# A change to a kernel

A Trainium2 kernel in raw Bass. Each change is traced through the code before it is run; then its result is given, and at the end why.

## The inputs

From the reference program:

~~~python
D_MODEL = 1024
BATCH = 1
SEQ = 256
DEPTH = 2
GRID_W = 64
CTX_LEN = 256
N_HEADS = 8
N_KV_HEADS = 2
HEAD_DIM = 128
Q_PER_KV = N_HEADS // N_KV_HEADS
ROPE_THETA = 10000.0
Q_BLOCK = 128
GLA_HEADS = 4
GLA_DK = D_MODEL // 2 // GLA_HEADS
GLA_DV = D_MODEL // GLA_HEADS
GLA_RANK = 16
GLA_TAU = 16.0
GLA_CHUNK = 64
CONV_CH = D_MODEL
CONV_WIDTH = 31
D_FF = -(-8 * D_MODEL // (3 * 256)) * 256
ALPHA = (2.0 * DEPTH) ** 0.25
BETA = (8.0 * DEPTH) ** -0.25
NORM_EPS = 1e-6
ATT_Q = N_HEADS * HEAD_DIM
ATT_KV = N_KV_HEADS * HEAD_DIM
GLA_K = GLA_HEADS * GLA_DK
GLA_V = GLA_HEADS * GLA_DV
N_BRANCH = 3
MEM_SPLITS = (ATT_KV, ATT_KV, GLA_K, GLA_V, 2 * GLA_RANK)
REST_SPLITS = (ATT_Q, GLA_K, GLA_V, 2 * CONV_CH, N_BRANCH * D_MODEL)
MEM_COLS = sum(MEM_SPLITS)
IN_COLS = MEM_COLS + sum(REST_SPLITS)
HEAD_DIM_2 = 64
FOX_HEADS = 4
NSA_HEADS = 8
NSA_KV_GROUPS = 2
DIL_HEADS = 4
MIX_WIDTH = (FOX_HEADS + NSA_HEADS + DIL_HEADS) * HEAD_DIM_2
ROPE_THETA_2 = 500000.0
def setup_inputs(seed=0):
    out = dict(first_inputs(seed))
    for name, value in second_inputs(seed + 1).items():
        if name != "x":
            out[name + "_2"] = value
    return out
def setup_inputs(seed=0):
    import zlib
    import numpy as np
    out = dict(_drawn_inputs(seed))
    spreads = {}
    factors = {'ctx': 3.836,
     'c_ctx': 3.323,
     'b_ada': 3.673,
     'q_norm': 39.428,
     'k_norm': 42.207,
     'gla_w_a2': 8.0,
     'gla_b_a': 5.391,
     'gla_norm': 60.843,
     'conv_b_dw': 8.0,
     'conv_ln_g': 31.841,
     'conv_ln_b': 28.435,
     'b_nsa_gate_2': 8.0,
     'cmp_pos_k_2': 4.086,
     'conv_b_2': 4.732}
    for name, (base, spread) in spreads.items():
        noise = np.random.default_rng([zlib.crc32(name.encode()), seed]).standard_normal(out[name].shape)
        drawn = base * np.exp(spread * noise) if base else spread * noise
        out[name] = jnp.asarray(drawn.astype(out[name].dtype))
    for name, factor in factors.items():
        out[name] = (out[name] * factor).astype(out[name].dtype)
    return out
~~~

## The kernel

This version passes the check below. Parts that the changes do not touch are left out, as marked.

~~~python
from contextlib import ExitStack
import numpy as np
import concourse.bass as bass
from concourse import mybir
ALU = mybir.AluOpType
ACT = mybir.ActivationFunctionType
AXX = mybir.AxisListType.X
F32 = mybir.dt.float32
F32R = mybir.dt.float32r
BF16 = mybir.dt.bfloat16
I32 = mybir.dt.int32
P = 128
DEPTH = 2
EPS = 1e-6
ALPHA = (2.0 * DEPTH) ** 0.25
NSLOT = 6
NFF = 22
# ... lines 18 to 32 left out
NCOL = _at
class Engine:
# ... lines 35 to 38 left out
    def wait(self, *tokens):
        for t in tokens:
            if t is None:
                continue
            if isinstance(t, list):
                self.wait(*t)
                continue
            sem, value = t
            if self.seen.get(id(sem), 0) < value:
                self.seen[id(sem)] = value
                self.queue.append(lambda e, sem=sem, value=value: e.wait_ge(sem, value))
    def do(self, make, *tokens):
        self.wait(*tokens)
        self.count += 1
        self.queue.append(lambda e: make(e).then_inc(self.sem, 1))
# ... lines 54 to 57 left out
    def dma(self, out, in_, sem, *tokens):
        self.wait(*tokens)
        self.queue.append(lambda e: e.dma_start(out, in_).then_inc(sem, 16))
    def at(self, place, instructions):
        self.early.append((place, instructions))
    def whole(self):
        found, at = [], 0
        for place, instructions in self.early:
            found += self.queue[at:place] + instructions
            at = place
        return found + self.queue[at:]
    def now(self):
        return (self.sem, self.count)
class Bank:
    def __init__(self, ap):
        self.ap, self.free = ap, None
# ... lines 74 to 78 left out
def program(nc, A, out):
    with ExitStack() as ctx:
        def sb(name, shape, dt=F32):
            return ctx.enter_context(nc.sbuf_tensor(name, shape, dt))
        def sem(name):
            return ctx.enter_context(nc.semaphore(name))
# ... lines 85 to 91 left out
        def placed(name, shape):
            at = (nc.sbuf_base + 31) // 32 * 32
            return sb(name, shape), at
        def over(name, shape, at):
            return nc.alloc_sbuf_tensor_at(name, shape, F32R, offset=at)
        XT = sb("XT", [P, 8, 512])
        HT, at_ht = placed("HT", [P, 8, 512])
        MG, at_mg = placed("MG", [P, 8, 512])
        MGF = MG[:, :, :].rearrange("p a b -> p (a b)")
        RING, at_ring = placed("RING", [P, NSLOT, 1024])
        AR, at_ar = placed("AR", [P, 20480])
        CM = sb("CM", [P, 8, P])
        Z, at_z = placed("Z", [P, 7168])
        CG = Z[:, 0:5120]
        LGX = Z[:, 5120:7168].rearrange("p (k n) -> p k n", k=4)
# ... lines 107 to 112 stand in the diff
        WH0 = over("WH0", [P, 3, 1024], at_mg)
# ... lines 114 to 120 stand in the diff
        CVW = sb("CVW", [P, 248])
        SM = sb("SM", [P, 320])
        ROWS = sb("ROWS", [2, 1024])
        RS, at_rs = placed("RS", [P, 3, 512])
        RSR = over("RSR", [P, 3, 512], at_rs)
        banks = [Bank(ctx.enter_context(nc.psum_tensor(f"PS{i}", [P, 512], F32))) for i in range(8)]
        turn = [0]
        in_turn = [6]
        def ps():
            b = banks[turn[0] % in_turn[0]]
            turn[0] += 1
            return b
        ONES, M1024, M256, M128, IDENT, R1, R2, ZERO = (CM[:, i, :] for i in range(8))
        def mm(out_, lhsT, rhs, start, stop, *tokens):
            pe.quiet(lambda e: e.matmul(out_, lhsT, rhs, start=start, stop=stop), *tokens)
        def mmt(out_, lhsT, rhs, start, stop, *tokens):
            return pe.do(lambda e: e.matmul(out_, lhsT, rhs, start=start, stop=stop), *tokens)
        def transpose(out_, in_, n, *tokens):
            return pe.do(lambda e: e.transpose(out_, in_, IDENT[0:n, 0:n]), *tokens)
        def tt(eng, out_, a, b, op, *tokens):
            return eng.do(lambda e: e.tensor_tensor(out_, a, b, op), *tokens)
        def ts(eng, out_, a, s1, s2, op0, op1, *tokens):
            if op1 is None:
                return eng.do(lambda e: e.tensor_scalar(out_, a, s1, None, op0), *tokens)
            return eng.do(lambda e: e.tensor_scalar(out_, a, s1, s2, op0, op1), *tokens)
        def stt(out_, a, s, b, op0, op1, *tokens):
            return dve.do(lambda e: e.scalar_tensor_tensor(out=out_, in0=a, scalar=s, in1=b, op0=op0, op1=op1),
                          *tokens)
        def copy(out_, a, *tokens):
            return dve.do(lambda e: e.tensor_copy(out_, a), *tokens)
# ... lines 151 to 154 left out
        def af(out_, a, f, *tokens, bias=0.0, scale=1.0, total=None):
            if total is not None:
                return act.do(lambda e: e.activation(out_, a, f, bias=bias, scale=scale, accum_out=total), *tokens)
            return act.do(lambda e: e.activation(out_, a, f, bias=bias, scale=scale), *tokens)
        def fence(hold_pe=True):
            now = [e.now() for e in (pe, dve, act, pool) if e.count]
            for e in (pe, dve, act, pool):
                if e is not pe or hold_pe:
                    e.wait(now)
            return now
        def col(name, l, i=0, rows=P):
            c = COL_AT[name, l] + i
            return COL[0:rows, c:c + 1]
# ... lines 168 to 174 left out
        def load(src, width=1024):
# ... lines 176 to 181 left out
        def blocks(name, l, ct, kt_total=8):
            n = (kt_total + 7) // 8
            found = []
# ... lines 185 to 189 left out
        side = [None]
        def beside(n):
            for _ in range(n if side[0] is not None else 0):
                if next(side[0], 0) == 0:
                    side[0] = None
                    break
# ... lines 196 to 198 left out
        def split_phase(ring):
            uppers.update(ring=ring, n=ring.shape[1], floor=len(act.queue), marks=[], free={}, first=split_at[0])
        def split(slot, t, width):
# ... lines 202 to 209 left out
            act.at(place, wait + [lambda e: e.activation(ring[:, j, 0:width], RING[:, slot, 0:width], ACT.Copy)
                                  .then_inc(s_wh, 1)])
            pool.wait((s_wh, n + 1))
            pool.queue.append(lambda e: e.tensor_tensor(RINGL[:, slot, 0:width], RING[:, slot, 0:width],
                                                        ring[:, j, 0:width], ALU.subtract).then_inc(s_wl, 1))
            return j, (s_wl, n + 1)
        def project(name, l, ct, src, cols, kt_total=8, width=P, after=None):
            b = ps()
            n = cols.stop - cols.start
            pe.wait(b.free, after)
            for i, t, k0, k in blocks(name, l, ct, kt_total):
                if isinstance(src, (tuple, list)):
                    u, t = split(i, t, k * P)
                    w_up, w_lo = uppers["ring"][:, u, :], RINGL[:, i, :]
                    pe.wait(t)
                    for j in range(k):
                        kt = k0 + j
                        pe.wait(src[2][kt])
                        c = slice(j * P, j * P + width)
                        o = b.ap[0:width, 0:n]
                        mm(o, w_up[:, c], src[0](kt, cols), kt == 0, False)
                        mm(o, w_up[:, c], src[1](kt, cols), False, False)
                        (mmt if j == k - 1 else mm)(o, w_lo[:, c], src[0](kt, cols), False, kt == kt_total - 1)
                    uppers["free"][u] = pe.now()
                else:
                    pe.wait(t)
                    for j in range(k):
                        kt = k0 + j
                        (mmt if j == k - 1 else mm)(
                            b.ap[0:width, 0:n], RING[:, i, j * P:j * P + width], src[:, kt, cols],
                            kt == 0, kt == kt_total - 1)
                used_up(i)
            return b, pe.now()
        def project_tok(name, l, g, tiles, width, per, emit, src=None):
            bs = [ps() for _ in tiles]
            pe.wait([b.free for b in bs])
            for q in range(8 // per):
# ... lines 247 to 251 left out
                for b, tile in zip(bs, tiles):
                    for j in range(per):
# ... lines 254 to 256 left out
                        last = mmt if j == per - 1 else mm
# ... lines 258 to 270 left out
        def of(t, at=0, n=512):
            if len(t.shape) == 3:
                return lambda k, c: t[:, k, c]
            return lambda k, c: t[:, at + n * k + c.start:at + n * k + c.stop]
        def among(*tiles):
            return lambda k, c: tiles[k][:, c]
        def part(full, upper, lower, k, cols, *tokens):
            t = act.do(lambda e: e.activation(upper(k, cols), full(k, cols), ACT.Copy), *tokens)
            return dve.do(lambda e: e.tensor_tensor(lower(k, cols), full(k, cols), upper(k, cols), ALU.subtract), t)
        def parts(full, upper, lower, cols, *tokens):
            return upper, lower, [part(full, upper, lower, k, cols, *tokens) for k in range(8)]
# ... lines 282 to 295 left out
        def reload(dst, src, *tokens):
            late.append((sem(f"s_late{len(late)}"), 16))
            sp_place[0] = len(act.queue)
            sp.dma(dst, src, late[-1][0], *tokens)
            return late[-1]
        XA, CA = slice(0, 256), slice(256, 512)
        BOTH = slice(0, 512)
# ... lines 303 to 306 left out
        def over_features(src, nk, mean, n, *tokens):
            b = ps()
            pe.wait(b.free, *tokens)
            for kt in range(nk):
                (mmt if kt == nk - 1 else mm)(b.ap[:, 0:n], mean, src(kt), kt == 0, kt == nk - 1)
            return b, pe.now()
        def rstd_of(b, t, n, i, *tokens):
            r = RS[:, i, 0:n]
            b.free = af(r, b.ap[:, 0:n], ACT.Sqrt, t, dve.now(), *tokens, bias=COL[:, NCOL:NCOL + 1])
            return r, recip(r, r, b.free)
        def center_scale(src, dst, sq, cols, t_in):
            n = cols.stop - cols.start
            b, t = over_features(lambda k: src[:, k, cols], 8, M1024, n, t_in)
            fill(1)
            b2 = ps()
            pe.wait(b2.free)
            for h in range(2):
                ks = slice(4 * h, 4 * h + 4)
                t1 = tt(dve, dst[:, ks, cols], src[:, ks, cols], bc(b.ap[:, 0:n], 1, 4), ALU.subtract, t)
                t2 = af(sq[:, ks, 0:n], dst[:, ks, cols], ACT.Square, t1)
                pe.wait(t2)
                for k in range(4 * h, 4 * h + 4):
                    (mmt if k % 4 == 3 else mm)(b2.ap[:, 0:n], M1024, sq[:, k, 0:n], k == 0, k == 7)
            b.free = t1
            t3 = pe.now()
            fill(1)
            r, t3 = rstd_of(b2, t3, n, 0)
            out_t = []
            for h in range(2):
# ... lines 336 to 350 stand in the diff
            for k in range(8):
                af(XT[:, k, cols], XT[:, k, cols], ACT.Identity, ts_[k // 4],
                   bias=col(b, l, k), scale=col(g, l, k))
            return act.now()
        def residual(l, name, ct, src, cols, kt_total, gate, tmp, after):
            n = cols.stop - cols.start
            b, t = project(name, l, ct, src, cols, kt_total, after=after)
            for s, c in ((0, XA), (1, CA)):
                if c.start < cols.stop:
                    w = slice(c.start - cols.start, c.stop - cols.start)
                    t1 = af(tmp[:, w], b.ap[:, w], ACT.Copy, t, dve.now(),
                            scale=MOD[:, l, 8 * gate + ct, s:s + 1])
            b.free = t1
            return stt(XT[:, ct, cols], XT[:, ct, cols], ALPHA, tmp[:, 0:n], ALU.mult, ALU.add, t1)
# ... lines 365 to 416 left out
        def view(a, n, m, src=None):
            return (AR if src is None else src)[:, a:a + n * m].rearrange("p (k n) -> p k n", k=n)
        OG = view(0, 8, 512)
        QG = view(4096, 4, 512)
        KG = view(6144, 4, 512)
        VG = view(8192, 4, 1024)
        LGS = [LGX, view(12288, 4, 512)]
        ST = view(14336, 8, 256)
        KGT = view(16384, 2, 512)
        GLRT = AR[:, 17408:17920]
        XE = view(17920, 8, 128)
        QSTB = [view(18944, 2, 256), view(3584, 2, 256, MGF)]
        ATB = [view(19456 + 512 * i, 2, 256) for i in range(2)]
        EX = [view(1792 * i, 14, 128, MGF) for i in range(2)]
        KW = view(0, 4, 512, MGF)
# ... lines 432 to 445 stand in the diff
                    b.free = af(dst, b.ap[:, 0:dst.shape[-1]], ACT.Copy, t, scale=scale)
                return f
            b = ps()
            pe.wait(b.free)
            i, t = load(A["w_glr"][l], 256)
            H = hp[0]
            u, t = split(i, t, 256)
            pe.wait(t, H[2])
            for kt in range(8):
                w = slice(kt * 32, kt * 32 + 32)
                mm(b.ap[0:32, :], uppers["ring"][:, u, w], H[0](kt, BOTH), kt == 0, False)
                mm(b.ap[0:32, :], uppers["ring"][:, u, w], H[1](kt, BOTH), False, False)
                (mmt if kt == 7 else mm)(b.ap[0:32, :], RINGL[:, i, w], H[0](kt, BOTH), False, kt == 7)
# ... lines 459 to 479 left out
        def gla_gates(seq, t_in):
            LG = LGS[seq]
            for tile in range(2):
                for d in range(2):
# ... lines 484 to 487 left out
                    t1 = af(GT, b.ap[:, :], ACT.Abs, t, dve.now())
# ... lines 489 to 491 left out
        def gla_states():
            LG = LGS[1]
            for d in range(2):
                for tile in range(2):
# ... lines 496 to 498 left out
                    if far:
                        mmt(b.ap[:, :], ONES, LG[:, 2 * (1 - tile) + d, :], False, True)
                    w = KW[:, 2 * d + tile, :]
                    b.free = af(w, b.ap[:, :], ACT.Exp, pe.now(), scale=1.0 / 16)
                    tt(dve, w, w, KGT[:, tile, :], ALU.mult, act.now())
            fill(2)
            for h in range(4):
                b = ps()
                pe.wait(b.free, dve.now())
                for d in range(2):
                    for tile in range(2):
                        mmt(b.ap[:, d * 256:d * 256 + 256], KW[:, 2 * d + tile, h * P:h * P + P],
                            VG[:, 2 + tile, h * 256:h * 256 + 256], tile == 0, tile == 1)
                b.free = af(ST[:, 2 * h:2 * h + 2, :], b.ap[:, :].rearrange("p (d n) -> p d n", d=2),
                            ACT.Copy, pe.now())
# ... lines 514 to 531 stand in the diff
                t0 = copy(SM[:, 32:33], XE[:, 0, 127:128], tx)
                t0 = copy(SM[:, 33:34], XE[:, 5, 0:1], tx)
                for tile in range(2):
                    q = QG[:, h, c0 + tile * P:c0 + tile * P + P]
                    k = KG[:, h, c0 + tile * P:c0 + tile * P + P]
                    tt(dve, XE[:, 4 * tile:4 * tile + 2, :], XE[:, 4 * tile:4 * tile + 2, :], bc(q, 1, 2),
                       ALU.mult, t0)
                    tt(dve, XE[:, 4 * tile + 2:4 * tile + 4, :], XE[:, 4 * tile + 2:4 * tile + 4, :],
                       bc(k, 1, 2), ALU.mult, t0)
                t_xe = dve.now()
                if states:
                    copy(QST[:, 0, 0:128], XE[:, 0, :], t_xe, qst_free[h % 2])
                    copy(QST[:, 1, 128:256], XE[:, 5, :])
                    ts(dve, QST[:, 0, 128:256], XE[:, 4, :], SM[:, 32:33], None, ALU.mult, None)
                    ts(dve, QST[:, 1, 0:128], XE[:, 1, :], SM[:, 33:34], None, ALU.mult, None)
                t_cross[0] = dve.now()
            def cross(h):
                at = ATB[h % 2]
                b = ps()
                mm(b.ap[:, 0:128], XE[:, 2, :], XE[:, 4, :], True, True, b.free, t_cross[0])
                xe_free[0] = mmt(b.ap[:, 128:256], XE[:, 7, :], XE[:, 1, :], True, True)
                copy(at[:, 0, 128:256], b.ap[:, 0:128], pe.now(), at_free[h % 2])
                b.free = copy(at[:, 1, 0:128], b.ap[:, 128:256])
            def levels(u):
                h, tile = u // 2, u % 2
                if tile == 0:
                    weights(h)
# ... lines 559 to 577 stand in the diff
                    cross(h)
                at = ATB[h % 2]
                q = QG[:, h, c0 + tile * P:c0 + tile * P + P]
                k = KG[:, h, c0 + tile * P:c0 + tile * P + P]
                ex = EX[tile]
                b1, b2 = ps(), ps()
                pe.wait(b1.free, b2.free, gram_in[tile])
                for n in range(4):
                    (mmt if n == 3 else mm)(b1.ap[:, n * P:n * P + P], ex[:, 7 + n, :], ex[:, n, :], True, True)
                for n in range(4, 7):
                    mm(b2.ap[:, (n - 4) * P:(n - 3) * P], ex[:, 7 + n, :], ex[:, n, :], True, True)
                t = mmt(b2.ap[:, 384:512], k, q, True, True)
                ex_free[tile] = t
                dst = at[:, tile, tile * P:tile * P + P]
# ... lines 592 to 600 left out
            def values(h):
                at = ATB[h % 2]
# ... lines 603 to 617 left out
            def norm(h):
# ... lines 619 to 633 left out
        def att_projections(l, qcols):
# ... lines 635 to 645 left out
            def norm(i):
# ... lines 647 to 664 left out
        def attend(q0, k0, nk):
            n = nk * P
            MXC, NMC, DEN, REC = (SM[:, 64 + 16 * i:80 + 16 * i] for i in range(4))
            done = {}
            t_in = [dve.now(), act.now()]
            def weigh(u):
# ... lines 671 to 678 left out
                b.free = t = af(pq, b.ap[:, 0:n], ACT.Exp, t, done.get(("turned", u - 5)),
                                bias=NMC[:, c], scale=SCALE1, total=DEN[:, c])
                done["exp", u] = t
            def scale(u):
# ... lines 683 to 710 left out
        def merge(l, cols, branch, name, src):
            n = cols.stop
            tmp = [AR[:, 17408 + 512 * i:17408 + 512 * i + n] for i in range(2)]
            t_in = [dve.now(), act.now()]
# ... lines 715 to 727 left out
        def gla_gated(l, cols, qt_free):
            toks = []
# ... lines 730 to 739 left out
        YP = AR[:, 8192:12768].rearrange("p (k s n) -> p k s n", k=8, s=2)
        ZC = view(12800, 8, 512)
        CSQ = view(8192, 8, 512)
        def glu(l, cols, qp):
# ... lines 744 to 750 left out
            t0 = dve.do(lambda e: e.memset(YP[:, :, :, 271:286], 0.0))
# ... lines 752 to 764 left out
        def taps(l, cols):
            ns = cols.stop // 256
            last = {}
# ... lines 768 to 778 left out
        def conv_norm(l, cols):
            n = cols.stop
            t_in = dve.now()
# ... lines 782 to 784 left out
            for k in range(0, 8, 2):
                ks = slice(k, k + 2)
# ... lines 787 to 792 left out
            for k in range(8):
                t1 = tt(dve, ZC[:, k, cols], ZC[:, k, cols], r, ALU.mult, tr)
                t1 = af(ZC[:, k, cols], ZC[:, k, cols], ACT.Silu, t1,
                        bias=col("conv_ln_b", l, k), scale=col("conv_ln_g", l, k))
                cp[2].append(part(of(ZC), *cp[0:2], k, cols, t1, t))
                if k % 4 == 3:
                    yield
        cp = [of(ARR, 8192), of(ARR, 12800), []]
        FF = view(0, NFF, 512)
        def ffn(l, cols):
            n = cols.stop
            tmp = [AR[:, 12288 + 512 * i:12288 + 512 * i + n] for i in range(3)]
            used = [dve.now()] * 3
            free = [ARR[:, 11264 + 512 * i:11776 + 512 * i] for i in (0, 1, 5, 6, 7, 8, 9, 12, 13, 14, 15, 16, 17)]
            free += [MGR[:, k, :] for k in range(8)] + [RSR[:, 1, :]]
            ffp = among(*free), of(ARR), []
            for j in range(NFF):
                bg, tg = project("w_ff_gate", l, j, hp[0], cols)
# ... lines 811 to 816 stand in the diff
            ffp[2].append(part(of(FF), *ffp[0:2], NFF - 1, cols, ff_t))
# ... lines 818 to 823 stand in the diff
        fill_all()
# ... lines 825 to 839 stand in the diff
                tt(pool, HT[:, k, :], ARR[:, 512 * k:512 * k + 512], HTR[:, k, :], ALU.add, t)
            fence(False)
            pe.wait(dve.now())
            for e in (pe, dve):
                e.wait(t_cg)
            gla_states()
            fence()
            if not last:
                gla_outputs(l, 1, False)
                fence()
            fill(1)
            gla_outputs(l, 0, True)
            fence(False)
            split_phase(WH1)
# ... lines 854 to 871 left out
            beside(1000)
            cp[2] = []
            side[0] = conv_norm(l, cols)
            merge(l, cols, 1, "w_gla_o", op)
            beside(1000)
            fill_all()
            merge(l, cols, 2, "w_conv_o", cp)
            fence()
            mp = parts(of(MG), of(HTR), of(MGR), cols)
            for ct in range(8):
                residual(l, "w_out", ct, mp, cols, 8, 2, AR[:, 16384 + 512 * (ct % 2):16896 + 512 * (ct % 2)], None)
            fence()
            if not last:
# ... lines 885 to 902 stand in the diff
        VX = AR[:, 4096:5632].rearrange("p (t h n) -> p t h n", t=2, h=6)
        TK = AR[:, 7168:8192].rearrange("p (a g n) -> p a g n", a=2, g=2)
        XW = AR[:, 8192:9152].rearrange("p (a k g n) -> p a k g n", a=2, k=16, g=2)
        HID = AR[:, 9152:9272].rearrange("p (a j n) -> p a j n", a=2, j=2)
        KCMP = AR[:, 9280:9296]
        VC = AR[0:15, 9296:9424]
        W2 = AR[:, 9600:9984].rearrange("p (j n) -> p j n", j=2)
        MIX = view(10240, 8, 256)
        PB = [AR[:, 12288 + 384 * i:12672 + 384 * i] for i in range(4)]
        PQ = [AR[:, 13824 + 384 * i:14208 + 384 * i] for i in range(4)]
        GQ = AR[:, 15360:15408].rearrange("p (t n) -> p t n", t=2)
        PC = AR[:, 15424:15664].rearrange("p (u q n) -> p u q n", u=8, q=2)
        PCT = AR[0:15, 15872:17920].rearrange("p (u n) -> p u n", u=8)
        TB = [AR[:, 17920 + 512 * i:18432 + 512 * i] for i in range(4)]
        CT8 = AR[0:4, 20224:20480]
        CNT = CG[:, 0:384]
# ... lines 919 to 925 stand in the diff
        IDB, MQ = CBF[:, 0:128], CBF[:, 128:512]
        DQ, CQM = CBF[:, 512:896], CBF[:, 896:1024]
# ... lines 928 to 963 stand in the diff
            done = {}
            def raw(i):
                b, t = project("w_in2", l, i, hp[0], X)
                b.free = done[i] = qk_t[i] = af(QK[:, i, :], b.ap[:, 0:256], ACT.Copy, t)
            def rotate(i):
# ... lines 969 to 971 left out
                b = ps()
                t = mmt(b.ap[:, 0:256], R2, dst, True, True, b.free, done[i])
                tmp = TB[i % 2][:, 0:256]
                b.free = tt(dve, tmp, b.ap[:, 0:256], ROPE[:, 1, :], ALU.mult, t, dve.now())
                t = tt(dve, dst, dst, ROPE[:, 0, :], ALU.mult)
                qk_t[i] = tt(dve, dst, dst, tmp, ALU.add, t)
# ... lines 978 to 991 left out
            lf = LFT[:, 2]
# ... lines 993 to 1060 left out
        def attention2(compressing):
            done = {}
            def weigh(u):
# ... lines 1064 to 1074 left out
                parts = ((0, slice(0, 128)), (1, slice(128, 384)))
# ... lines 1076 to 1078 left out
                for qt, w in parts:
                    b.free = t = af(pq[:, w], b.ap[:, w], ACT.Exp, t, done.get(("turned", u - 4)),
                                    bias=NMX[:, u, qt:qt + 1], scale=SCALE2, total=DN[:, u, qt:qt + 1])
# ... lines 1082 to 1087 left out
            def scale(u):
                kind, par, q, k, v, o, br, _ = UNITS[u]
                pq = PQ[u % 4]
                parts = ((0, slice(0, 128)), (1, slice(128, 384)))
# ... lines 1092 to 1147 left out
            def compressed_over():
                t = t_pc[0]
                for i in range(4):
# ... lines 1151 to 1155 left out
                    b.free = t_cmp[0] = af(PCT[:, 2 * i:2 * i + 2, :],
                                           b.ap[0:15, :].rearrange("p (u n) -> p u n", u=2), ACT.Copy, pe.now())
            in_turn[0] = 6
            steps = [weigh, scale, lambda u: None, turn_over, values]
            for i in range(24 + len(steps) - 1):
                if i in (1, 3):
                    next(compressing, None)
                if i == 5:
                    compressed()
                if i == 8:
                    compressed_over()
                for n, f in enumerate(steps):
# ... lines 1168 to 1181 stand in the diff
            fp = of(ARR, 5632, 256), of(ARR, 0, 256), []
            def one(j):
                b, t = project("w_up", l, j, hp[0], X)
                tp = TB[(j // NFF + 2 * (j % NFF)) % 4][:, 0:256]
                w = [CVW[:, 44 * n + j:44 * n + j + 1] for n in range(3)]
                t = af(tp, b.ap[:, 0:256], ACT.Identity, t, ts_.get((j % NFF) - 2), t_cv[0],
                       bias=col("conv_b_2", l, j), scale=w[2])
                t = stt(tp[:, 1:256], b.ap[:, 0:255], w[1], tp[:, 1:256], ALU.mult, ALU.add, t)
                b.free = stt(tp[:, 2:256], b.ap[:, 0:254], w[0], tp[:, 2:256], ALU.mult, ALU.add, t)
                return tp, b.free
            for j in range(NFF):
                ta, t1 = one(j)
                tb, t2 = one(j + NFF)
                t1 = af(ta, ta, ACT.Silu, t1)
                if j:
# ... lines 1197 to 1228 stand in the diff
        sp.wait([(slot_sem[i], 16 * slot_uses[i]) for i in range(NSLOT)])
        block = ctx.enter_context(nc.Block())
        def run(queue, e):
            for f in queue.whole():
                f(e)
# ... lines 1234 to 1248 left out
def shape_constants():
# ... lines 1250 to 1265 left out
    cg = np.zeros((128, 5120), f)
# ... lines 1267 to 1282 left out
    pos = np.arange(256)
    inv = (np.float32(10000.0) ** (-np.arange(0, 64, 2, dtype=f) / f(64))).astype(f)
    ang = np.concatenate([(pos // 64).astype(f)[:, None] * inv, (pos % 64).astype(f)[:, None] * inv], 1)
    rope1 = np.stack([np.repeat(np.cos(ang).T, 2, 0), np.repeat(np.sin(ang).T, 2, 0)], 1).astype(f)
    return cm, cg, rope1
def shape_constants_2():
    f = np.float32
    i = np.arange(128)
# ... lines 1291 to 1294 left out
    def count(o):
        ok = o >= 0
        return (ok & (o <= 128)).astype(f) + (ok & (o % 4 == 0)) + (ok & (o % 16 == 0))
    parts = ((0, 0), (128, 0), (128, 128))
    for n, (q0, k0) in enumerate(parts):
        c[:, 128 * n:128 * n + 128] = count(off(k0, q0)).T
    ends = np.arange(15) * 16 + 31
    seen = ends[:, None] <= np.arange(256)[None, :]
# ... lines 1303 to 1310 stand in the diff
        b[:, 128 + 128 * n:256 + 128 * n] = np.where(off(k0, q0).T >= 0, 0.0, MASKED)
        b[:, 512 + 128 * n:640 + 128 * n] = np.where(count(off(k0, q0)).T > 0, 0.0, MASKED)
    for u in range(4):
        for qt in range(2):
            a = 896 + 32 * u + 16 * qt
            b[:, a:a + 15] = np.where(seen[:, 128 * qt:128 * qt + 128].T, 0.0, MASKED)
    c[:, 2560:3072] = (b.view(np.uint32) >> 16).astype(np.uint16).view(f)
# ... lines 1318 to 1328 left out
    n, k, c = w.shape
    return np.ascontiguousarray(w.reshape(n, 8, 128, c).transpose(0, 2, 1, 3)).reshape(n, 128, 8 * c)
def columns(v):
    return v.reshape(-1, 128).T
def arrange(inp):
# ... lines 1334 to 1341 stand in the diff
    a["w_ada"] = by_tokens(inp["w_ada"], 512, 2)
    w = inp["w_in"]
    cut = lambda lo, n: w[:, :, lo:lo + n]
    a["w_k"] = by_features(cut(0, 256))
    a["w_v"] = by_tokens(cut(256, 256), 256, 4)
    a["w_kg"] = by_features(cut(512, 512))
# ... lines 1348 to 1367 left out
    kc, vc, ks, vs, kw, vw = kv
# ... lines 1369 to 1377 left out
    cg2 = shape_constants_2()
# ... lines 1379 to 1405 left out
~~~

## The check

Each version is built for the chip and then run in the instruction-level simulator with its race detector on. The run must end, and the outputs must be finite and agree with the reference within bounds. A version can fail by a data race, a semaphore race, a deadlock, NaN or inf, wrong values, a read of memory that it has not written, or a refusal by the build. The simulator fills memory that was never written with NaN and refuses most reads of bytes that still belong to an earlier tile.

## Change 1, to the kernel above

~~~diff
--- before.py
+++ after.py
@@ -107,6 +107,7 @@
         RINGL = over("RINGL", [P, NSLOT, 1024], at_ring)
         HTR = over("HTR", [P, 8, 512], at_ht)
         HTH = over("HTH", [P, 8, 512], at_z)
+        ZR = over("ZR", [P, 7168], at_z)
         WH1 = over("WH1", [P, 3, 1024], at_z + 4 * 4096)
         MGR = over("MGR", [P, 8, 512], at_mg)
         HTH2 = over("HTH2", [P, 8, 256], at_z + 4 * 3072)
@@ -114,7 +115,7 @@
         WH2 = over("WH2", [P, 4, 1024], at_mg)
         ARR = over("ARR", [P, 20480], at_ar)
         ROPE = sb("ROPE", [P, 2, 256])
-        COL = sb("COL", [P, NCOL + 1])
+        COL = sb("COL", [P, NCOL + 2])
         MOD = sb("MOD", [P, 2, 48, 2])
         WA, at_wa = placed("WA", [P, 2, 512])
         WAR = over("WAR", [P, 2, 512], at_wa)
@@ -336,15 +337,17 @@
                 ks = slice(4 * h, 4 * h + 4)
                 out_t.append(tt(dve, dst[:, ks, cols], dst[:, ks, cols], bc(r, 1, 4), ALU.mult, t3))
             return out_t
-        def modulate(l, cols, shift, scale, t_in):
+        def modulate(l, cols, shift, scale, upper):
             sq = AR[:, 0:4096].rearrange("p (k n) -> p k n", k=8)
-            ts_ = center_scale(XT, HT, sq, cols, t_in)
+            ts_ = center_scale(XT, HT, sq, cols, None)
+            toks = []
             for k in range(8):
                 for s, c in ((0, XA), (1, CA)):
                     if c.start >= cols.start and c.stop <= cols.stop:
-                        af(HT[:, k, c], HT[:, k, c], ACT.Identity, ts_[k // 4],
-                           bias=MOD[:, l, 8 * shift + k, s:s + 1], scale=MOD[:, l, 8 * scale + k, s:s + 1])
-            return act.now()
+                        t = af(HT[:, k, c], HT[:, k, c], ACT.Identity, ts_[k // 4],
+                               bias=MOD[:, l, 8 * shift + k, s:s + 1], scale=MOD[:, l, 8 * scale + k, s:s + 1])
+                toks.append(part(of(HT), upper, of(HTR), k, cols, t))
+            return upper, of(HTR), toks
         def post(cols, g, b, l, t_in):
             sq = AR[:, 0:4096].rearrange("p (k n) -> p k n", k=8)
             ts_ = center_scale(XT, XT, sq, cols, t_in)
@@ -432,14 +435,20 @@
         GT = MGF[:, 3584:4096]
         LM = CG[:, 0:896].rearrange("p (k n) -> p k n", k=7)
         DIAG2 = CG[:, 896:1024]
-        CF = CG[:, 1024:2816]
-        CB = CG[:, 2816:4608]
-        INP, INS, EXS, EXP = (CG[:, 4608 + 128 * i:4736 + 128 * i] for i in range(4))
+        CF = ZR[:, 1024:2816]
+        CB = ZR[:, 2816:4608]
+        SUMS = [ZR[:, 4608 + 128 * i:4736 + 128 * i] for i in range(4)]
+        LU = [ARR[:, 16384 + 512 * i:16896 + 512 * i].rearrange("p (k n) -> p k n", k=4) for i in range(2)]
+        LL = [ZR[:, 5120:7168].rearrange("p (k n) -> p k n", k=4),
+              ARR[:, 12288:14336].rearrange("p (k n) -> p k n", k=4)]
+        EXS, EXP = (ZR[:, 4608 + 128 * i:4736 + 128 * i].bitcast(F32) for i in (2, 3))
         QT = view(4096, 8, 512)
         KT = view(12288, 2, 512)
         VT = view(13312, 4, 256)
         PT = [view(14336 + 1024 * i, 4, 256) for i in range(3)]
         SQ = [AR[:, 17408 + 512 * i:17920 + 512 * i] for i in range(6)]
+        def exact(*tokens):
+            af(ZR[:, 1024:5120], CG[:, 1024:5120], ACT.Copy, *tokens)
         def gla_projections(l, qcols):
             def keep(dst, scale=1.0):
                 def f(b, t):
@@ -514,18 +523,24 @@
         def gla_outputs(l, seq, states):
             c0 = 256 * seq
             LG = LGS[seq]
-            lt = [dve.now()]
+            lt, lu_free = {}, [None, None]
+            def log_parts(h):
+                c = slice(h * P, h * P + P)
+                t = af(LU[h % 2], LG[:, :, c], ACT.Copy, dve.now() if h == 0 else None, lu_free[h % 2])
+                lt[h] = [tt(dve, LL[seq][:, :, c], LG[:, :, c], LU[h % 2], ALU.subtract, t)]
+            log_parts(0)
+            lt[0].append(act.now())
             def weights(h):
                 at = ATB[h % 2]
                 QST = QSTB[h % 2]
                 tx = []
                 for tile in range(2):
                     b = ps()
-                    pe.wait(b.free, lt)
-                    lf = LG[:, 2 * tile, h * P:h * P + P]
-                    lb = LG[:, 2 * tile + 1, h * P:h * P + P]
-                    for n, (g, m) in enumerate(((lf, INP), (lb, INS), (lf, EXS), (lb, EXP))):
-                        mmt(b.ap[:, n * P:n * P + P], g, m, True, True)
+                    pe.wait(b.free, lt[h])
+                    for n, m in enumerate(SUMS):
+                        g = 2 * tile + n % 2
+                        mm(b.ap[:, n * P:n * P + P], LU[h % 2][:, g, :], m, True, False)
+                        mmt(b.ap[:, n * P:n * P + P], LL[seq][:, g, h * P:h * P + P], m, False, True)
                     b.free = af(XE[:, 4 * tile:4 * tile + 4, :], b.ap[:, :].rearrange("p (k n) -> p k n", k=4),
                                 ACT.Exp, pe.now(), xe_free[0], scale=1.0 / 16)
                 tx = act.now()
@@ -559,19 +574,25 @@
                 q = QG[:, h, c0 + tile * P:c0 + tile * P + P]
                 k = KG[:, h, c0 + tile * P:c0 + tile * P + P]
                 ex = EX[tile]
-                lf = LG[:, 2 * tile, h * P:h * P + P]
-                lb = LG[:, 2 * tile + 1, h * P:h * P + P]
+                head = slice(h * P, h * P + P)
                 for c in range(4):
                     n = 448
                     b = ps()
-                    mm(b.ap[:, 0:n], lf, CF[:, c * n:c * n + n], True, False, b.free)
-                    mmt(b.ap[:, 0:n], lb, CB[:, c * n:c * n + n], False, True)
+                    pe.wait(b.free)
+                    for g, m in enumerate((CF, CB)):
+                        m = m[:, c * n:c * n + n]
+                        mm(b.ap[:, 0:n], LU[h % 2][:, 2 * tile + g, :], m, g == 0, False)
+                        (mmt if g else mm)(b.ap[:, 0:n], LL[seq][:, 2 * tile + g, head], m, False, g == 1)
                     flat = MGF[:, 1792 * tile + c * n:1792 * tile + c * n + n]
                     b.free = af(flat, b.ap[:, 0:n], ACT.Exp, pe.now(), ex_free[tile], scale=1.0 / 16)
                     if c == 1:
                         tt(dve, ex[:, 0:7, :], ex[:, 0:7, :], bc(q, 1, 7), ALU.mult, act.now())
                 tt(dve, ex[:, 7:14, :], ex[:, 7:14, :], bc(k, 1, 7), ALU.mult, act.now())
                 gram_in[tile] = dve.now()
+                if tile:
+                    lu_free[h % 2] = pe.now()
+                elif h < 3:
+                    log_parts(h + 1)
             def grams(u):
                 h, tile = u // 2, u % 2
                 if tile == 0:
@@ -811,6 +832,7 @@
                 bu, tu = project("w_ff_up", l, j, hp[0], cols)
                 bg.free = af(tmp[j % 3], bg.ap[:, 0:n], ACT.Silu, tg, used[j % 3])
                 bu.free = used[j % 3] = tt(dve, FF[:, j, cols], tmp[j % 3], bu.ap[:, 0:n], ALU.mult, bg.free, tu)
+                beside(1)
                 if j:
                     ffp[2].append(part(of(FF), *ffp[0:2], j - 1, cols, ff_t))
                 ff_t = bu.free
@@ -818,6 +840,37 @@
             for ct in range(8):
                 residual(l, "w_ff_down", ct, ffp, cols, NFF, 5, AR[:, 16384 + 512 * (ct % 2):16896 + 512 * (ct % 2)],
                          dve.now() if ct == 0 else None)
+        def tables(now):
+            posi, pf, ang, k, r = (AR[:, 512 * i + 256:512 * i + 512] for i in range(5))
+            posi = posi.bitcast(I32)
+            t_p = reload(posi, A["pos"].partition_broadcast(P), now)
+            yield
+            t = copy(pf, posi, t_p)
+            yield
+            t_a = t = ts(dve, ang, pf, COL[:, NCOL + 1:NCOL + 2], None, ALU.mult, None, t)
+            yield
+            big = 1.5 * 2.0 ** 23
+            c1 = 6.28125
+            c2 = float(np.round(1.9353071795864769e-3 * 2.0 ** 20) / 2.0 ** 20)
+            c3 = 1.9353071795864769e-3 - c2
+            for n, shift in ((1, 0.0), (0, 0.25)):
+                t = ts(dve, k, ang, 1.0 / (2.0 * np.pi), shift, ALU.mult, ALU.add, t_a, t)
+                yield
+                t = ts(dve, k, k, big, None, ALU.add, None, t)
+                yield
+                t = ts(dve, k, k, -big, None, ALU.add, None, t)
+                yield
+                t = stt(r, k, -c1, ang, ALU.mult, ALU.add, t)
+                yield
+                t = stt(r, k, -c2, r, ALU.mult, ALU.add, t)
+                yield
+                t = stt(r, k, -c3, r, ALU.mult, ALU.add, t)
+                yield
+                t = ts(dve, r, r, float(2.0 * np.pi * shift), 3.1415925, ALU.add, ALU.min, t)
+                yield
+                t = ts(dve, r, r, -3.1415925, None, ALU.max, None, t)
+                t = af(ROPE[:, n, :], r, ACT.Sin, t)
+                yield
         t_wa, t_cv, hp = [None], [None], [None]
         t_cg = None
         side_pe[0] = ada(0, 0, 2)
@@ -825,15 +878,14 @@
         for l in range(DEPTH):
             last = l == DEPTH - 1
             cols = XA if last else BOTH
-            now = fence()
+            now = [e.now() for e in (pe, dve, act, pool)]
             t_wa[0] = reload(WA[0:33, :, :], A["wa"][l], now)
             t_cv[0] = reload(CVW[:, :], A["cvw"][l], now)
             if l == 0:
-                modulate(l, BOTH, 0, 1, now)
-                fence()
+                exact()
+                split_phase(WH0)
+                hp[0] = modulate(l, BOTH, 0, 1, of(ARR))
                 side_pe[0] = ada(l, 2, 6)
-            split_phase(WH0)
-            hp[0] = parts(of(HT), of(ARR), of(HTR), BOTH)
             gla_projections(l, cols)
             t = pe.now()
             for k in range(8):
@@ -885,18 +937,20 @@
                 side_pe[0] = ada(l + 1, 0, 6)
             post(cols, "ln1_g", "ln1_b", l, None)
             fence()
-            modulate(l, cols, 3, 4, None)
-            fence()
-            hp[0] = parts(of(HT), of(HTH), of(HTR), cols)
+            hp[0] = modulate(l, cols, 3, 4, of(HTH))
+            if last:
+                side[0] = tables([e.now() for e in (pe, dve, act, pool)])
             ffn(l, cols)
+            beside(1000)
             now = fence()
-            if not last:
-                t_cg = reload(CG, A["cg"], now)
+            t_cg = reload(CG, A["cg"], now) if not last else reload(CG[:, 0:3072], A["cg2"], now)
             post(cols, "ln2_g", "ln2_b", l, None)
             if not last:
                 fence()
                 fill_all()
-                modulate(l + 1, BOTH, 0, 1, None)
+                exact(t_cg)
+                split_phase(WH0)
+                hp[0] = modulate(l + 1, BOTH, 0, 1, of(ARR))
         in_turn[0] = 8
         X = slice(0, 256)
         QK = view(0, 16, 256)
@@ -919,7 +973,6 @@
         C01 = CG[:, 384:414].rearrange("p (q n) -> p q n", q=2)
         BNG = CG[:, 416:464].rearrange("p (l n) -> p l n", l=2)
         TRI = CG[:, 2176:2304]
-        INVF = CG[:, 2304:2305]
         POSE = CG[:, 2320:2384].rearrange("p (l a k) -> p l a k", l=2, a=2)
         BFG = CG[:, 2400:2408].rearrange("p (l h) -> p l h", l=2)
         CBF = CG[:, 2560:3072].bitcast(BF16)
@@ -928,36 +981,22 @@
         LFT = SM[:, 272:296].rearrange("p (a t h) -> p a t h", a=3, t=2)
         MX, NMX, DN, RC = (SM[:, 32 + 48 * i:80 + 48 * i].rearrange("p (u q) -> p u q", q=2) for i in range(4))
         CM_ = [SM[:, 224 + 16 * i:240 + 16 * i].rearrange("p (u q) -> p u q", q=2) for i in range(3)]
-        def tables(now):
-            posi = TB[0][:, 0:256].bitcast(I32)
-            t = reload(posi, A["pos"].partition_broadcast(P), now)
-            ang, k, r, pf = TB[1][:, 0:256], TB[2][:, 0:256], TB[3][:, 0:256], TB[0][:, 256:512]
-            t = copy(pf, posi, t)
-            t = ts(dve, ang, pf, INVF, None, ALU.mult, None, t)
-            big = 1.5 * 2.0 ** 23
-            c1 = 6.28125
-            c2 = float(np.round(1.9353071795864769e-3 * 2.0 ** 20) / 2.0 ** 20)
-            c3 = 1.9353071795864769e-3 - c2
-            for n, shift in ((1, 0.0), (0, 0.25)):
-                t = ts(dve, k, ang, 1.0 / (2.0 * np.pi), shift, ALU.mult, ALU.add, dve.now(), act.now())
-                t = ts(dve, k, k, big, None, ALU.add, None, t)
-                t = ts(dve, k, k, -big, None, ALU.add, None, t)
-                t = stt(r, k, -c1, ang, ALU.mult, ALU.add, t)
-                t = stt(r, k, -c2, r, ALU.mult, ALU.add, t)
-                t = stt(r, k, -c3, r, ALU.mult, ALU.add, t)
-                t = ts(dve, r, r, float(2.0 * np.pi * shift), 3.1415925, ALU.add, ALU.min, t)
-                t = ts(dve, r, r, -3.1415925, None, ALU.max, None, t)
-                af(ROPE[:, n, :], r, ACT.Sin, t)
-        def rms(l, name, src_of, dst_of):
-            sq = view(10240, 8, 256)
-            for h in range(2):
-                ks = slice(4 * h, 4 * h + 4)
-                t = af(sq[:, ks, :], src_of(ks), ACT.Square, dve.now(), act.now())
-            b, t = over_features(lambda k: sq[:, k, :], 8, M1024, 256, t)
+        def normed(l, name, at, toks):
+            sq = view(at, 8, 256)
+            b = ps()
+            pe.wait(b.free)
+            for k in range(8):
+                t = af(sq[:, k, :], XT[:, k, X], ACT.Square, toks[k])
+                t = mmt(b.ap[:, 0:256], M1024, sq[:, k, :], k == 0, k == 7, t)
             r, t = rstd_of(b, t, 256, 0)
+            found = []
             for k in range(8):
-                stt(dst_of(k), src_of(slice(k, k + 1)).rearrange("p a n -> p (a n)"), col(name, l, k), r,
-                    ALU.mult, ALU.mult, t)
+                t1 = stt(HT[:, k, X], XT[:, k, X], col(name, l, k), r, ALU.mult, ALU.mult, t)
+                if k:
+                    found.append(part(of(HT), of(HTH2), of(HTR), k - 1, X, t0))
+                t0 = t1
+            found.append(part(of(HT), of(HTH2), of(HTR), 7, X, t0))
+            return of(HTH2), of(HTR), found
         qk_t = {}
         def projections2(l):
             rope = {4, 5, 6, 7, 8, 9, 10, 12, 13, 14, 15}
@@ -1168,14 +1207,31 @@
                     if 0 <= i - n < 24:
                         f(i - n)
             in_turn[0] = 8
-        def mix_out(l, name, src, kt_total, norm):
+        def mix_out(l, name, src, kt_total, norm, at):
             f = view(12288, 8, 256)
-            for ct in range(8):
-                b, t = project(name, l, ct, src, X, kt_total)
-                b.free = af(f[:, ct, :], b.ap[:, 0:256], ACT.Copy, t)
-            fence()
-            rms(l, norm, lambda ks: f[:, ks, :], lambda k: f[:, k, :])
-            tt(dve, XT[:, :, X], XT[:, :, X], f, ALU.add, dve.now())
+            sq = view(at, 8, 256)
+            in_turn[0] = 7
+            bm = banks[7]
+            pe.wait(bm.free)
+            t_sq = []
+            for ct in range(9):
+                if ct < 8:
+                    b, t = project(name, l, ct, src, X, kt_total)
+                    af(f[:, ct, :], b.ap[:, 0:256], ACT.Copy, t)
+                    b.free = af(sq[:, ct, :], b.ap[:, 0:256], ACT.Square, t)
+                    t_sq.append(b.free)
+                if ct:
+                    t = mmt(bm.ap[:, 0:256], M1024, sq[:, ct - 1, :], ct == 1, ct == 8, t_sq[ct - 1])
+            in_turn[0] = 8
+            r, t = rstd_of(bm, t, 256, 0)
+            toks = []
+            for k in range(8):
+                t1 = stt(f[:, k, :], f[:, k, :], col(norm, l, k), r, ALU.mult, ALU.mult, t)
+                if k:
+                    toks.append(tt(dve, XT[:, k - 1, X], XT[:, k - 1, X], f[:, k - 1, :], ALU.add, t0))
+                t0 = t1
+            toks.append(tt(dve, XT[:, 7, X], XT[:, 7, X], f[:, 7, :], ALU.add, t0))
+            return toks
         def ffn2(l):
             ffv = view(0, NFF, 256)
             ts_ = {}
@@ -1197,32 +1253,26 @@
                     fp[2].append(part(of(ffv), *fp[0:2], j - 1, X, ts_[j - 1]))
                 ts_[j] = tt(dve, ffv[:, j, :], ta, tb, ALU.mult, t1, t2)
             fp[2].append(part(of(ffv), *fp[0:2], NFF - 1, X, ts_[NFF - 1]))
-            mix_out(l, "w_down", fp, NFF, "ffn_post_norm_2")
-        now = fence()
-        t_c = reload(CG[:, 0:3072], A["cg2"], now)
+            return mix_out(l, "w_down", fp, NFF, "ffn_post_norm_2", 14336)
+        fence()
         for e in (pe, dve, act, pool):
-            e.wait(t_c)
-        tables(now)
-        fence()
+            e.wait(t_cg)
         split_phase(WH2)
+        xt = [None] * 8
         for l in range(DEPTH):
-            now = fence()
+            now = [e.now() for e in (pe, dve, act, pool)]
             t_cv[0] = reload(CVW[:, 0:132], A["cvw2"][l], now)
             t_w2 = reload(AR[:, 9600:9984], A["w2"][l], now)
-            rms(l, "attn_pre_norm_2", lambda ks: XT[:, ks, X], lambda k: HT[:, k, X])
-            fence()
-            hp[0] = parts(of(HT), of(HTH2), of(HTR), X)
+            hp[0] = normed(l, "attn_pre_norm_2", 14336, xt)
             projections2(l)
             compressing = compress(l, t_w2)
             next(compressing)
             attention2(compressing)
             fence()
-            mix_out(l, "w_mix", parts(of(MIX), of(ARR, 14336, 256), of(ARR, 10240, 256), X), 8, "attn_post_norm_2")
-            fence()
-            rms(l, "ffn_pre_norm_2", lambda ks: XT[:, ks, X], lambda k: HT[:, k, X])
-            fence()
-            hp[0] = parts(of(HT), of(HTH2), of(HTR), X)
-            ffn2(l)
+            mp = parts(of(MIX), of(ARR, 14336, 256), of(ARR, 10240, 256), X)
+            xt = mix_out(l, "w_mix", mp, 8, "attn_post_norm_2", 18432)
+            hp[0] = normed(l, "ffn_pre_norm_2", 18432, xt)
+            xt = ffn2(l)
         sp.dma(out, XT[:, :, X], s_out, dve.now())
         sp.queue.append(lambda e: e.wait_ge(s_out, 16))
         sp.wait(late, [e.now() for e in (pe, dve, act, pool) if e.count])
@@ -1303,8 +1353,6 @@
     c[:, 384:399] = seen[:, 0:128].T
     c[:, 399:414] = seen[:, 128:256].T
     c[:, 2176:2304] = s <= t
-    inv = (f(500000.0) ** (f(-2.0) * np.arange(8, dtype=f) / f(16))).astype(f)
-    c[:, 2304] = np.where(i % 64 < 16, inv[i % 8], 0.0)
     b = np.zeros((128, 1024), f)
     b[:, 0:128] = np.eye(128)
     for n, (q0, k0) in enumerate(parts):
@@ -1334,8 +1382,11 @@
     f = np.float32
     a = {}
     a["cm"], a["cg"], a["rope1"] = shape_constants()
+    i = np.arange(128)
+    inv = (f(500000.0) ** (f(-2.0) * np.arange(8, dtype=f) / f(16))).astype(f)
+    inv = np.where(i % 64 < 16, inv[i % 8], 0.0).astype(f)[:, None]
     a["cols"] = np.concatenate([columns(inp[name][l]) for name, _ in COLS for l in range(DEPTH)]
-                               + [np.full((128, 1), EPS, f)], 1)
+                               + [np.full((128, 1), EPS, f), inv], 1)
     feat = lambda x: np.ascontiguousarray(x[0].T.reshape(8, 128, 256).transpose(1, 0, 2))
     a["x"], a["ctx"] = feat(inp["x"]), feat(inp["ctx"])
     a["cc"] = np.concatenate([columns(inp["c"][0]), columns(inp["c_ctx"])], 1)
~~~

### Trace

1. The hunks in order.
- `ZR`: float32r view over Z, 7168 columns. `COL` gains one column, and the host appends `inv`.
- `modulate` now calls `part` per k and returns the parts; its fences go.
- `CF`, `CB`, `SUMS` move to `ZR`. New `LU` (ARR 16384:17408), `LL` (ZR 5120:7168, ARR 12288:14336) and `exact`. `EXS`/`EXP` become bitcasts.
- `gla_outputs`: `log_parts`, `lt`, `lu_free`, and two matmuls per sum in `weights` and `levels`.
- `ffn` gains `beside(1)`. `tables` becomes a generator over AR 256:2560 that writes `ROPE`.
- Layer head: `fence()` is replaced by `now`. The `cg2` reload moves before `post`.
- `rms` becomes `normed`. `mix_out` uses bank 7 and returns tokens. Fences in the second model are removed.

2. Does `exact` read `CG` after it has landed?
- At l = 1 it waits on `t_cg`.
- At l = 0 the call is `exact()` with no token. The old `fence()` waited only on compute counters and `t_cg` is None, so the wait on the first `CG` load must lie in lines 365 to 416, which are left out.
- `exact` increments the ACT counter. `lt[0].append(act.now())` and the `fence()` after `gla_states()` put PE's reads of `ZR` behind it.
- `gla_states` lines 496 to 498 read `EXS`/`EXP`. The printed `fence(False)` does not hold PE, but `pe.wait(dve.now())` follows DVE work that has waited on later ACT tokens.
- A float32r destination for an ACT Copy is the form `part` already uses.

3. Is the float32r legality intact? The new matmuls pair `LU` or `LL` (float32r, written by ACT and DVE under those names) with `ZR` columns 1024:5120, written by `exact`. `LM` and `DIAG2` sit below column 1024 and are untouched. `CB` ends at 4608, `SUMS` at 5120, and `LL[0]` runs 5120:7168, matching `LGX`.

4. `log_parts` by hand.
- h = 0: ACT copies `LG[:, :, 0:128]` to `LU[0]`. DVE waits `t` and writes the remainder over the same bytes.
- `LU` lies over `KGT` (16384:17408), whose last read is in `gla_states`, closed by the `fence()` after it.
- `log_parts(1)` is issued in `levels(0)`, h = 0 and tile 0. `lu_free[0]` is set in `levels(1)`.
- `log_parts(2)` in `levels(2)` waits `lu_free[0]`, the token of the `mmt` behind the last `mm` reading `LU[0]`. `log_parts(3)` in `levels(4)` waits `lu_free[1]` from `levels(3)`.
- `weights(h)` waits `lt[h]`, and `levels` follows on the PE queue.
- Index check: `g = 2*tile + n % 2` gives lf, lb, lf, lb against INP, INS, EXS, EXP, as before.
- Accumulation: each column group in `weights` has start then stop before the next start, so no two groups are open together. In `levels`, only `g == 0` on the upper matmul starts.
- `gla_states` reads `LGS[1]` before `gla_outputs(l, 1)` overwrites it.

5. `modulate` with parts. In layer heads the upper half is `of(ARR)`, bytes 0:4096, the same as `sq`.
- The variance matmuls on `sq` finish before `rstd_of`, which precedes `ts_`, which the Identity waits on. The overwrite is therefore ordered.
- `part` waits `t` on ACT before reading `HT`.
- After the `post` at the end of layer 0, `fence()` stands before `exact` and `modulate`.
- The mid-layer upper half `HTH` covers Z 0:4096. The reload of `CG` waits the `fence()` tokens after `ffn`.

6. `tables` addresses.
- Its five tiles are columns 256:512 of rows 0 to 4 of `FF`. On the last layer `cols` is XA, so `FF`, `part` and `sq` touch only columns 0:256.
- `free` starts at 11264. No overlap.
- `reload` waits all four engines' tokens, taken after the fence that follows `post`.
- `COL[:, NCOL+1]` comes from the host array, now NCOL+2 wide.

7. `tables` ordering across engines.
- Yields: 3 + 2 × 8 = 19, one per `beside(1)`, inside 22 trips.
- Pass n = 1 ends with `t = af(ROPE[:, 1, :], r, ACT.Sin, t)`.
- Pass n = 0 begins with `ts(dve, k, ang, ..., t_a, t)`, so DVE waits the Sin token before it rewrites `r`. That closes the write-after-read.
- The write of `ROPE` sits behind the `posi` chain, hence behind `now`, after every attention read of the first rope table.
- `post` overwrites only 0:256 of `sq` rows, after a fence.

8. `normed`, first call.
- `sq` is at 14336:16384, after `fence()`. With `toks` None, ACT has already waited in that fence.
- `stt` writes `HT[:, k]`. `part` for k−1 waits `t0`, and its DVE subtract writes `HTR[k-1]` only.
- `HTH2` occupies Z 3072:5120, outside `CG[:, 0:3072]`.
- `rstd_of` waits `dve.now()` before rewriting `RS[:, 0]`.

9. `mix_out` for `w_mix`.
- `f` is 12288:14336, `sq` is 18432:20480, and the parts are 14336:16384 and 10240:12288. All follow a `fence()`.
- With `in_turn` 7, `ps()` yields banks 0 to 6, so bank 7 stays one open group. `bm.free` is waited first and set in `rstd_of`.
- The Copy and the Square read one bank from ACT alone, and `b.free` is the later token.
- DVE's read of `f` follows `recip`, then Sqrt, then the last `mmt`, then `t_sq[7]`.

10. `normed` after `mix_out`.
- ACT rewrites `sq` at 18432 after `toks[k]`, a DVE token downstream of the last `mmt` that read it.
- `HT` and `HTH2` are rewritten after the attention fence.

11. `ffn2` without a fence.
- `TB` is 17920:19968, overlapping `sq` at 18432. The first ACT write waits on `project`, which waited on part tokens downstream of the `normed` matmuls. Closed.
- `ffv` is 0:5632, and the upper half (5632:11264) overwrites part of the MIX lower half at 10240, whose readers finished before `bm` closed.
- `w_down` writes `f` and `sq` at 14336 after PE tokens later than all `w_mix` reads. DVE's earlier reads of `f` precede `fp` tokens that PE waited on.

12. Next layer head.
- `now` is taken after the last DVE add.
- The reloads of `CVW` and AR 9600:9984 wait `now`, so the `w_down` reads of the upper half are over.
- `normed` rewrites `HT` after Sqrt, which follows all `w_up` matmuls on PE.
- In the first model at l = 1, `now` without a fence is only passed to `reload`. `gla_projections` waits the part tokens.
- `split_phase(WH0)` sets `floor` after the fence, so the early ACT copies into MG cannot land before it.
- The final `sp.dma(out, ..., dve.now())` covers the last add.

13. Weighing.
- No printed line shows an unordered pair, a bad index or an illegal operand.
- Several closures are transitive or rest on completion order within one engine, which the Trainium skill, "PSUM — Partial Sum Buffer", gives as strict FIFO queues for ScalarE and VectorE.
- The riskiest new access is the in-place write of `LL` and the reuse of `LU`, closed by `lu_free[h % 2] = pe.now()` and `pe.wait(b.free, lt[h])`.
- The next risk is the tokenless `exact()`, decided in omitted lines. If a fault exists, a data race from the removed fences is likeliest.
- The forecast is a pass.

Verdict before the run: it passes the check (chance of passing: 62 in 100).

### Result

The version passed the check.

## Why change 1 passed

A near version read memory that it had not written, or went out of bounds:

~~~text
RuntimeError: Attempt to read data for sbuf tensor Z (id: 12) accessed memory that's potentially conflicting with
  - ZR_52 (line 96, 
~~~

From that version to this one:

~~~diff
--- before.py
+++ after.py
@@ -442,5 +442,5 @@
         LL = [ZR[:, 5120:7168].rearrange("p (k n) -> p k n", k=4),
               ARR[:, 12288:14336].rearrange("p (k n) -> p k n", k=4)]
-        EXS, EXP = (CG[:, 4608 + 128 * i:4736 + 128 * i] for i in (2, 3))
+        EXS, EXP = (ZR[:, 4608 + 128 * i:4736 + 128 * i].bitcast(F32) for i in (2, 3))
         QT = view(4096, 8, 512)
         KT = view(12288, 2, 512)
~~~

The weak place is the name under which Z columns 1024:5120 are read once `exact` has run. `af(ZR[:, 1024:5120], CG[:, 1024:5120], ACT.Copy, *tokens)` rewrites those bytes through `ZR`, a second tensor placed at `at_z`. The deciding rule is the check's refusal to read bytes that belong to another tile, and the message shows it applied: a read of `Z` conflicting with `ZR_52`.

The near version kept `EXS, EXP` on `CG`, a slice of `Z`. For i = 2 and 3 these are columns 4864:4992 and 4992:5120, inside the range `exact` writes. In the earlier passing kernel the same `CG` views were safe because no `exact` rewrote those bytes under a second name between the load through `CG` and the reads. The message names no instruction. The reader is likely in the left-out lines of `gla_states`, since no printed line still uses either name.

`ZR[:, 4608 + 128 * i:4736 + 128 * i].bitcast(F32)` reads the same bytes under their last writer's name, as float32. `LM` and `DIAG2` end at column 1024 and may stay on `CG`. At l = 1 the reload through `CG` precedes `exact(t_cg)`, so each read again uses the last writer's name.

Both names address the same bytes, so the refusal is likely the simulator's alone; the chip is not run.

The trace in hindsight. At least two statements are loose. Step 5's "bytes 0:4096" are columns of `ARR`, not bytes. Step 13 cites strict FIFO queues for completion order, while the sentence it draws on states only the queue order for ScalarE and VectorE.

Steps 2 and 3 came nearest the deciding point: step 3 noted that `exact` writes `ZR` 1024:5120 and that `LM` and `DIAG2` lie below. The trace recorded `EXS`/`EXP` only as "bitcasts" and tested their order, never the name they are read under, so step 13 left out the risk the near version shows.

Step 2 rested on left-out lines: it stated the readers of `EXS`/`EXP` as fact, and said that the first `CG` wait "must lie in lines 365 to 416" although other lines are left out too. Step 12's `floor` argument rested on the omitted part of `split`.

The result settles, for the simulator only, the tokenless `exact()` and the removed fences.

To carry over. When a change rewrites SBUF bytes through a second tensor placed over the first, list every view that falls in the rewritten range, including those used in untouched functions, and check that each reads under the name that last wrote it.
